# A change to a kernel

A Trainium2 kernel in raw Bass. Each change is traced through the code before it is run; then its result is given, and at the end why.

## The inputs

From the reference program:

~~~python
D_MODEL = 2048
BATCH = 1
SEQ = 256
DEPTH = 2
D_FOURIER = D_MODEL // 2
FOURIER_GROUPS = 8
FOURIER_GROUP_DIM = D_FOURIER // FOURIER_GROUPS
V_HEAD_DIM = 128
D_ATTN = D_MODEL // 2
N_HEADS = D_ATTN // V_HEAD_DIM
QK_NOPE_DIM = 128
QK_ROPE_DIM = 64
QK_HEAD_DIM = QK_NOPE_DIM + QK_ROPE_DIM
Q_LORA_RANK = D_MODEL // 4
KV_LORA_RANK = D_MODEL // 8
D_MIX = D_FOURIER + D_ATTN
IN_SPLITS = (D_FOURIER, D_FOURIER, Q_LORA_RANK, KV_LORA_RANK, QK_ROPE_DIM, D_ATTN)
D_IN = sum(IN_SPLITS)
ROPE_THETA = 10000.0
Q_BLOCK = 128
NORM_EPS = 1e-6
DEEPNORM_ALPHA = (2 * DEPTH) ** 0.25
DEEPNORM_BETA = (8 * DEPTH) ** -0.25
EPS = 1e-6
POOL_WINDOWS = (2, 4, 8, 16)
POOL_GROUPS = len(POOL_WINDOWS)
POOL_WIDTH = D_MODEL // 2
POOL_GC = POOL_WIDTH // POOL_GROUPS
DSA_HEADS = 16
DSA_HEAD_DIM = 64
DSA_WIDTH = DSA_HEADS * DSA_HEAD_DIM
IDX_HEADS = 16
IDX_DIM = 64
DSA_MAX_TOPK = 256
SWA_Q_HEADS = 32
SWA_KV_HEADS = 4
SWA_HEAD_DIM = 64
SWA_WIDTH = SWA_Q_HEADS * SWA_HEAD_DIM
def setup_inputs(seed=0):
    out = dict(first_inputs(seed))
    for name, value in second_inputs(seed + 1).items():
        if name != "x":
            out[name + "_2"] = value
    return out
def setup_inputs(seed=0):
    import zlib
    import numpy as np
    out = dict(_drawn_inputs(seed))
    spreads = {}
    factors = {'b_ada': 4.751,
     'q_norm': 8.0,
     'w_q_b': 3.031,
     'kv_norm': 8.0,
     'even_norm_2': 3.85,
     'even_pool_scale_2': 8.0,
     'even_q_gain_2': 8.0,
     'even_k_gain_2': 8.0,
     'odd_norm_2': 8.0,
     'odd_q_gain_2': 8.0,
     'odd_k_gain_2': 8.0,
     'odd_sinks_2': 34.63}
    for name, (base, spread) in spreads.items():
        noise = np.random.default_rng([zlib.crc32(name.encode()), seed]).standard_normal(out[name].shape)
        drawn = base * np.exp(spread * noise) if base else spread * noise
        out[name] = jnp.asarray(drawn.astype(out[name].dtype))
    for name, factor in factors.items():
        out[name] = (out[name] * factor).astype(out[name].dtype)
    return out
~~~

## The kernel

This version passes the check below. Parts that the changes do not touch are left out, as marked.

~~~python
import math
from collections import Counter
from contextlib import ExitStack
import numpy as np
import concourse.bass as bass
from concourse import mybir
F32 = mybir.dt.float32
F32R = mybir.dt.float32r
I32 = mybir.dt.int32
ALU = mybir.AluOpType
ACT = mybir.ActivationFunctionType
AX = mybir.AxisListType
D = 2048
S = 256
KT = D // 128
# ... lines 16 to 21 left out
NSTG = 9
EXTRA = 9
NSPLIT = 4
# ... lines 25 to 27 left out
QT, QR, KN, VV, KR, UU, PP, PT, LAT, FM = 0, 2048, 3072, 5120, 7168, 7424, 9472, 10496, 11520, 13056
RAW, SQ = 3072, 4608
# ... lines 30 to 33 left out
PLACE = dict(qn=16, kvn=24, ps=28, en=36, on=52, even_q_gain_2=68, even_k_gain_2=69, odd_q_gain_2=70, odd_k_gain_2=71)
# ... lines 35 to 37 left out
        self.free = [(b, ()) for b in bufs]
    def get(self):
        return self.free.pop(0)
    def put(self, b, *signals):
        self.free.append((b, signals))
class Plan:
# ... lines 44 to 47 left out
        self.jobs = []
        self.banks = Free([0, 1])
        self.pairs = Free([0, 1, 2])
        self.tmps = Free([0, 1])
        self.his = Free(range(NSPLIT))
# ... lines 53 to 73 left out
        self.ar = ()
        self.mm_last = self.ln_in = self.later = self.pool_mm = self.toep = None
        self.ss = None
    def tick(self, name, by=1):
        self.count[name] += by
        return (name, self.count[name])
    def step(self, kind, **s):
        self.order.append((kind, s))
        return s
# ... lines 83 to 118 left out
    def prep(self, job):
        slot, free = self.stgs.get()
        while not self.starting and slot >= NSTG:
            self.retired.extend(free)
            slot, free = self.stgs.get()
        job["slot"] = slot
        ld = self.tick(f"landed{slot}", 16 * len(job["src"]))
        job["ld"] = ld
        self.step("load", slot=slot, src=job["src"], free=free)
        if job["mode"] == "split":
            hi, hfree = self.his.get()
            job["hi"] = hi
            a, b = self.tick("hi"), self.tick("lo")
            self.step("split", slot=slot, n=job["n"], hi=hi, ld=ld, hfree=hfree, hi_done=a)
            job["split"] = b
        elif job["mode"] == "ada":
            job["dve"](job)
    def run(self):
        n = len(self.jobs)
        held, weights = [], 0
        for i in range(n + AHEAD):
            job = self.jobs[i] if i < n else dict(mode=None)
            fill = job["mode"] in ("split", "raw", None)
            if weights == AHEAD and fill:
                j = next(x for x in held if x["mode"] in ("split", "raw"))
                if j.get("first"):
                    j["first"]()
            if i < n:
                if job.get("last_chunk"):
                    self.starting = False
                self.prep(job)
                held.append(job)
            weights += fill
            if 2 <= i < n + 2 and self.jobs[i - 2]["mode"] == "pe":
                self.jobs[i - 2]["mm"](self.jobs[i - 2])
            while weights > AHEAD or self.starting and len(held) > AHEAD:
                j = held.pop(0)
                if j.get("pre"):
                    j["pre"]()
                if j.get("mm") and j["mode"] != "pe":
# ... lines 159 to 161 left out
                if j["mode"] in ("split", "raw"):
# ... lines 163 to 165 left out
    def group(self, cols, units, post, pre=None, late=None):
        g = {}
        n = sum(c[2] for c in cols)
        for q in range(8):
            src, at = [], 0
            for (w, c0, m) in cols:
                src.append((at, m, w, 2 * q, c0))
                at += m
            def body(job, q=q):
                if q == 0:
                    g["pair"], g["free"] = self.pairs.get()
                tok = self.tick("mm")
                self.step("mm", q=q, pair=g["pair"], free=g["free"] if q == 0 else (), split=job["split"],
                          hi=job["hi"], slot=job["slot"], units=units, h=[self.h[2 * q], self.h[2 * q + 1]],
                          h_hi=[self.h_hi[2 * q], self.h_hi[2 * q + 1]] if job.get("fresh") else None)
                self.his.put(job["hi"], tok)
                self.stgs.put(job["slot"], tok)
                g["mm"] = tok
                self.mm_last = tok
# ... lines 185 to 189 left out
                    self.pair_put(g["pair"], *free)
            self.jobs.append(dict(mode="split", src=src, n=n, mm=body, pre=pre if q == 0 else late if q == 3 else None,
                                  post=done if q == 7 else None))
    def direct(self, nk, src, units, base, post, Tk, pre=None):
        g = {}
        nq = nk // 2
        for q in range(nq):
            def body(job, q=q):
                free = ()
# ... lines 199 to 212 stand in the diff
        per = 1024 // n
        for q in range(KT // per):
            def body(job, q=q):
                free = ()
                if q == 0:
                    st["a"], free = self.accs.get()
                    st["t"] = [None, None]
                prev = list(st["t"])
                for i in range(per):
                    st["t"][i] = self.tick("ada")
                self.step("ada", slot=job["slot"], per=per, n=n, q=q, a=st["a"], free=free, prev=prev, ld=job["ld"])
                self.stgs.put(job["slot"], st["t"][per - 1])
            def fin():
                f = c0 // 128
                acc = st["t"][per - 1]
                mm = None
                if c0 < 2 * D:
# ... lines 230 to 232 left out
                    self.step("ada_col", bank=b, free=fr, n=n, per=per, a=st["a"], acc=acc, mm=mm, f=f, o=48 * l + f,
                              add=c0 >= D, mod_free=self.mod_free)
                    for g in range(n // 512):
                        self.mod[l, c0 // 512 + g] = u
                    self.banks.put(b, u)
                else:
                    for g in range(n // 512):
                        b, fr = self.now(self.banks)
                        mm, u = self.tick("ada_mm"), self.tick("gate_row")
                        gg = c0 // 512 + g - 8
# ... lines 243 to 247 left out
            src = (0, n, f"w_ada{l}", per * q, c0)
            out.append(dict(mode="ada", src=[src], n=n, dve=body, post=fin if q == KT // per - 1 else None))
        return out
    def ada_pe(self, g):
        st, out = {}, []
        for q in range(KT // 2):
            for half in range(2):
                def body(job, q=q, half=half):
                    if half == 0:
                        st["shift"] = job
# ... lines 258 to 262 left out
                    self.step("adap", q=q, bank=st["bank"], free=st["free"] if q == 0 else (),
                              slots=[other["slot"], job["slot"]], ld=[other["ld"], job["ld"]])
                    self.stgs.put(other["slot"], mm)
                    self.stgs.put(job["slot"], mm)
                    st["mm"] = mm
                    if q == KT // 2 - 1:
# ... lines 269 to 272 left out
                src = (0, 512, "w_ada0", 2 * q, half * D + g * 512)
                out.append(dict(mode="pe", src=[src], n=512, mm=body))
# ... lines 275 to 282 left out
    def transposed(self, how, l, qs):
        for q in qs:
# ... lines 285 to 288 left out
            a, hh, c = self.tick("tr_even" if q % 2 == 0 else "tr_odd"), self.tick("h_hi"), self.tick("h_lo")
            self.h_hi[2 * q] = self.h_hi[2 * q + 1] = hh
            need = [t for k in (2 * q, 2 * q + 1) for t in (self.mod[l, 4 + k // 4], self.mod[l, k // 4])] if how == "mod" else []
            self.step("trans", q=q, how=how, bank=b, free=fr, src=toks, mm=mm, tmp=i, tfree=ifree, need=need, aff=a,
                      hh=hh, h_free=self.h_free)
# ... lines 294 to 311 left out
    def post_norm(self, l):
        tk = [self.tick("post_norm") for _ in range(4)]
        s = dict(l=l, ln=self.ln_in, x=self.x[1, 3], mv=self.small(4), v=self.small(2), y=self.small(2), t=self.small(2),
                 z_free=self.z_free, out=tk)
# ... lines 316 to 322 left out
        self.ar = (tk[3],)
# ... lines 324 to 344 left out
    def y_split(self, qs, last):
        c = None
        for q in qs:
            hh, c = self.tick("h_hi"), self.tick("h_lo")
# ... lines 349 to 353 left out
        self.pbuf.free = [f for f in self.pbuf.free if f[0] != 3]
        self.later()
        c = self.y_split((6, 7), None)
        self.z_free = c
# ... lines 358 to 396 left out
    def mla(self, l):
        w = f"w_in{l}"
        Tk, arf = {}, []
# ... lines 400 to 403 left out
        def raw_post(first, n):
            def post(pair, mm):
                free = []
                if l == 0 and first == 0:
                    arf.extend(self.retired)
                    arf.extend(t for slot, toks in self.stgs.free for t in toks if slot >= NSTG)
                for b in range(n):
                    c, a = self.tick("raw"), self.tick("raw_sq")
                    self.step("raw_out", pair=pair, b=b, o=(first + b) * S, mm=mm, free=tuple(arf), raw=c)
                    Tk["sq", first + b], Tk["raw", first + b] = a, c
                    free += [c]
                if first == 4:
                    a = self.tick("kr_out")
                    self.step("kr_out", pair=pair, mm=mm, free=tuple(arf))
                    free.append(a)
# ... lines 419 to 435 left out
        def latents():
# ... lines 437 to 444 left out
            ry = self.tick("lat_y")
            yield
            i, ifree = yield from self.take(self.tmps)
            d = self.tick("lat_diag")
            self.step("lat_diag", tmp=i, tfree=ifree, y=y, ry=ry)
            yield
            yield
            yield
            m2 = self.tick("lat_bc")
# ... lines 454 to 463 stand in the diff
        def u_post(j):
            def post(pair, mm):
                a = self.tick("u_out")
                self.step("u_out", pair=pair, mm=mm, j=j, free=tuple(arf))
                Tk["u", j] = a
                for g in range(4 * j, 4 * j + 4):
                    self.start(fourier(g))
                return [a]
            return post
# ... lines 473 to 503 left out
        def need_lat():
            self.drain(lambda: "lat" in Tk and "kr" in Tk)
# ... lines 506 to 515 left out
        def q_src(q, g):
            at, out = 0, []
            for o, n in ((0, 128), (192, 128), (128, 64), (320, 64)):
                out.append((at, n, f"w_q_b{l}", 2 * q, g * 384 + o))
                at += n
            return out
        for g in range(4):
            self.direct(4, lambda q, g=g: q_src(q, g), UQ, 0, q_post(g), Tk, pre=need_lat)
        def kv_post(g):
            def post(pair, mm):
                a, c = self.tick("k_out"), self.tick("v_out")
                self.step("kv_out", pair=pair, mm=mm, g=g, free=tuple(arf), lat=Tk["lat"])
# ... lines 528 to 534 left out
        for g in range(4):
            self.direct(2, lambda q, g=g: [(0, 512, f"w_kv_b{l}", 2 * q, g * 512)], UKV, 4, kv_post(g), Tk)
# ... lines 537 to 587 left out
    def softmax_heads(self, kind, h, Tk, qtok, ktok, ttok, rq, mask, zb):
# ... lines 589 to 591 left out
        mm = self.tick("sm_mm")
        self.step("sm_mm", layer=kind, h=h, banks=[b0, b1], free=[f0, f1], q=qtok, k=ktok)
        yield
        L, nm, nmx, ss, es, ex, d = ([None, None] for _ in range(7))
# ... lines 596 to 627 left out
        mm = self.tick("sv_mm")
# ... lines 629 to 638 left out
        mm = None
# ... lines 640 to 662 left out
    def k_norm(self, parts, sq, raw, gq, gk, Tk, second=False):
# ... lines 664 to 692 left out
    def even(self):
        w = "even_w_in"
        Tk, arf = {}, []
# ... lines 696 to 727 left out
        def scores():
            last = None
            while ("k", 0) not in Tk or "iw" not in Tk:
                yield
            for h in range(0, 16, 2):
# ... lines 733 to 736 left out
                L, a = [None, None], [None, None]
# ... lines 738 to 743 left out
                for n in range(2):
# ... lines 745 to 747 left out
                    last = c
# ... lines 749 to 806 left out
        Tk, arf, tm = {}, [], {}
# ... lines 808 to 843 left out
    def interleave(self, n0, extra, n1, some):
        body = self.jobs[n0:]
# ... lines 846 to 875 left out
    def whole(self):
# ... lines 877 to 879 left out
        first, rest = self.jobs[0:24], self.jobs[24:]
# ... lines 881 to 916 left out
        self.jobs[6]["pre"] = setup_bias
        self.jobs[14]["pre"] = setup
        n0 = len(self.jobs)
        self.jobs.extend(rest)
        self.w_out(0, "w_out0")
        ex = []
        for c0 in (2 * D, 2 * D + 1024):
            ex += self.ada(0, c0, 1024)
        for c0 in (0, 1024, D, D + 1024):
            ex += self.ada(1, c0, 1024)
# ... lines 927 to 933 left out
        for c0 in (2 * D, 2 * D + 1024):
            ex += self.ada(1, c0, 1024)
# ... lines 936 to 950 left out
def unit(kind, bk, off, c0, n=128, t=0):
    return dict(kind=kind, bk=bk, off=off, c0=c0, n=n, t=t)
# ... lines 953 to 960 left out
    def wait_ge(self, signal):
        if signal is None:
            return
        name, v = signal
        if self.passed.get(name, 0) < v:
            self.passed[name] = v
            self.eng.wait_ge(SEM[name], v)
# ... lines 968 to 970 left out
SEM = {}
def build(nc, A):
    with ExitStack() as ctx:
        def sb(name, shape, dt=F32):
            return ctx.enter_context(nc.sbuf_tensor(name, shape, dt))
# ... lines 976 to 980 left out
        SEM.clear()
        for n in names:
            SEM[n] = ctx.enter_context(nc.semaphore(n))
        with ExitStack() as same:
            stg = [same.enter_context(nc.sbuf_tensor(f"stg{i}", [128, 2, 512], F32)) for i in range(NSTG)]
            AR = same.enter_context(nc.sbuf_tensor("AR", [128, 14080], F32))
        wlo = [sb(f"wlo{i}", [128, 2, 512], F32R) for i in range(NSTG)]
        ARL = sb("ARL", [128, 14080], F32R)
        whi = [sb(f"whi{i}", [128, 2, 512], F32R) for i in range(NSPLIT)]
# ... lines 990 to 996 stand in the diff
        for whole, tiles in ((AR, stg), (ARL, wlo)):
            tiles += [whole[:, 3072 + i * 1024:4096 + i * 1024].rearrange("p (k n) -> p k n", k=2) for i in range(EXTRA)]
        RX = sb("RX", [128, 768])
        CZ = RX[:, 0:512].rearrange("p (k n) -> p k n", k=16)
        IDN = sb("IDN", [128, 128])
        ONE = sb("ONE", [128, 128])
        ROT = sb("ROT", [128, 128])
        SWP = sb("SWP", [128, 128])
        HLF = sb("HLF", [128, 192])
        TRI = sb("TRI", [128, 128])
        COS = sb("COS", [128, S])
        SIN = sb("SIN", [128, S])
        CSS = sb("CSS", [128, 2, 256])
        CF = sb("CF", [128, 2, 128])
        ROWS = sb("ROWS", [80, 128])
        VEC = sb("VEC", [128, 80])
        BRW = sb("BRW", [96, 128])
        BCL = sb("BCL", [128, 96])
        CA = sb("CA", [128, 16])
        MOD = sb("MOD", [128, 32])
        IB = sb("IB", [128, 3])
        INVF, BLK = IB[:, 0:1], IB[:, 1:3]
        STA = sb("STA", [128, 2, 4, 6])
        SM = sb("SM", [128, 512])
        RIW = sb("RIW", [128, 144])
        SNK = sb("SNK", [128, 32])
        SS2 = sb("SS2", [128, 8])
        PM = [ctx.enter_context(nc.psum_tensor(f"PM{i}", [128, 512], F32)) for i in range(4)]
        PB = [ctx.enter_context(nc.psum_tensor(f"PB{i}", [128, 512], F32)) for i in range(4)]
        PM += PB[2:4]
        scr = nc.dram_tensor("r_scratch", [64, 384], F32, kind="Internal").ap()
        cst = A["consts"]
        XN = Z[:, :, :].rearrange("p k s -> p (k s)").rearrange("p (t n) -> p t n", t=2)
# ... lines 1030 to 1035 left out
        def ar(o, n):
            return AR[:, o:o + n]
        def sm(o, n):
            return SM[:, o:o + n]
        def bcast(ap, n):
            return bass.AP(ap.tensor, ap.offset, [list(ap.ap[0]), [0, n]])
# ... lines 1042 to 1045 left out
        def staged(s, i):
            t = stg[s["slot"]]
            return t[:, i, :] if s["per"] == 2 else t[:, :, :].rearrange("p k n -> p (k n)")
        def pbuf(i):
            return RX[:, 0:512] if i == 2 else ar(LAT if i == 3 else PP + 512 * i, 512)
# ... lines 1051 to 1069 left out
        def sync(e):
# ... lines 1071 to 1075 left out
            for kind, s in plan.order:
                if kind == "load":
                    slot = s["slot"]
                    q.wait_all(s["free"])
                    for (at, n, w, k, c0) in s["src"]:
                        if n <= 512:
                            dst = stg[slot][:, :, at:at + n]
                            src = weights[w][k * 128:(k + 2) * 128, c0:c0 + n].rearrange("(k p) n -> p k n", p=128)
                        else:
                            dst = stg[slot][:, :, :].rearrange("p k n -> p (k n)")
                            src = weights[w][k * 128:(k + 1) * 128, c0:c0 + n]
                        e.dma_start(dst, src).then_inc(SEM[f"landed{slot}"], 16)
            q.wait_ge(("out_landed", 128))
            q.wait_ge(("scr_landed", 32))
        def gpsimd(e):
            q = Queue(e)
            e.dma_start(BRW[:, :], A["b_ada"].rearrange("l (b p) -> (l b) p", p=128)).then_inc(SEM["brw_landed"], 16)
            for dst, src in (
# ... lines 1094 to 1097 left out
                e.dma_start(dst, src).then_inc(SEM["const_landed"], 16)
            for place, n, src in (("qn", 8, A["q_norm"]), ("kvn", 4, A["kv_norm"]), ("ps", 8, A["even_pool_scale_2"]),
                                  ("en", 16, A["even_norm_2"]), ("on", 16, A["odd_norm_2"])):
                at = PLACE[place]
                e.dma_start(ROWS[at:at + n, :], src.rearrange("l (b p) -> (l b) p", p=128)).then_inc(SEM["rows_landed"], 16)
            for name in ("even_q_gain_2", "even_k_gain_2", "odd_q_gain_2", "odd_k_gain_2"):
                at = PLACE[name]
                for h in range(2):
                    src = cst[0:1, 4608:4672] if name.startswith("even") and h == 0 else A[name]
                    e.dma_start(ROWS[at:at + 1, 64 * h:64 * h + 64], src).then_inc(SEM["rows_landed"], 16)
            e.dma_start(AR[0:1, 512:768].bitcast(I32), A["positions"]).then_inc(SEM["pos_landed"], 16)
            e.dma_start(AR[0:32, 384:416], A["rel_bias_2"]).then_inc(SEM["rel_landed"], 16)
            e.dma_start(SNK[:, :], bass.AP(A["odd_sinks_2"].tensor, 0, [[0, 128], [1, 32]])).then_inc(SEM["rel_landed"], 16)
            def toeplitz(dst, h0, n):
                src = bass.AP(scr.tensor, h0 * 384, [[1, 128], [384, n], [1, 256]])
                e.dma_start(dst.rearrange("p (h j) -> p h j", h=n), src).then_inc(SEM["toep_landed"], 16)
            for kind, s in plan.order:
# ... lines 1115 to 1123 left out
                elif kind == "ln_load":
                    q.wait_ge(s["scores"])
                    for o, v in ((0, A["ln_g"]), (D, A["ln_b"])):
                        src = bass.AP(v.tensor, s["l"] * D, [[0, 128], [1, D]])
                        e.dma_start(ar(o, D), src).then_inc(SEM["ln_landed"], 16)
# ... lines 1129 to 1147 left out
        def tensor(e):
# ... lines 1149 to 1151 left out
            def mm(out, l, r, start, stop):
                return e.matmul(out, l, r, start=start, stop=stop, skip_group_check=True)
            for kind, s in plan.order:
                if "bank" in s and kind != "setup":
                    B = PB[s["bank"]]
                if kind == "mm":
                    q.wait_all(s["free"])
                    q.wait_ge(s["split"])
                    H, L = whi[s["hi"]], wlo[s["slot"]]
                    ins = None
                    for kk in range(2) if s["h_hi"] else ():
                        k = 2 * s["q"] + kk
                        q.wait_ge(s["h_hi"][kk])
                        opened = set()
                        for u in s["units"]:
                            b = PM[2 * s["pair"] + u["bk"]]
                            first = k == 0 and u["bk"] not in opened
                            opened.add(u["bk"])
                            for W in (H, L):
                                w = W[:, kk, u["c0"]:u["c0"] + u["n"]]
                                if u["kind"] == "A":
                                    mm(b[0:u["n"], u["off"]:u["off"] + S], w, Hh[:, k, :], first and W is H, False)
                                else:
                                    tk = slice(u["t"] * 128, u["t"] * 128 + 128)
                                    mm(b[:, u["off"]:u["off"] + u["n"]], Hh[:, k, tk], w, first and W is H, False)
                    for kk in range(2) if s["h_hi"] else ():
                        k = 2 * s["q"] + kk
                        q.wait_ge(s["h"][kk])
                        for u in s["units"]:
                            b = PM[2 * s["pair"] + u["bk"]]
                            w = H[:, kk, u["c0"]:u["c0"] + u["n"]]
                            if u["kind"] == "A":
                                ins = mm(b[0:u["n"], u["off"]:u["off"] + S], w, Hl[:, k, :], False, k == KT - 1)
                            else:
                                tk = slice(u["t"] * 128, u["t"] * 128 + 128)
                                ins = mm(b[:, u["off"]:u["off"] + u["n"]], Hl[:, k, tk], w, False, k == KT - 1)
                    for kk in () if s["h_hi"] else range(2):
                        k = 2 * s["q"] + kk
                        q.wait_ge(s["h"][kk])
                        opened = set()
                        for u in s["units"]:
                            b = PM[2 * s["pair"] + u["bk"]]
                            first = k == 0 and u["bk"] not in opened
                            opened.add(u["bk"])
                            wh, wl = (W[:, kk, u["c0"]:u["c0"] + u["n"]] for W in (H, L))
                            if u["kind"] == "A":
                                out = b[0:u["n"], u["off"]:u["off"] + S]
                                mm(out, wh, Hh[:, k, :], first, False)
                                mm(out, wh, Hl[:, k, :], False, False)
                                ins = mm(out, wl, Hh[:, k, :], False, k == KT - 1)
                            else:
                                out = b[:, u["off"]:u["off"] + u["n"]]
                                tk = slice(u["t"] * 128, u["t"] * 128 + 128)
                                mm(out, Hh[:, k, tk], wh, first, False)
                                mm(out, Hh[:, k, tk], wl, False, False)
                                ins = mm(out, Hl[:, k, tk], wh, False, k == KT - 1)
# ... lines 1208 to 1216 stand in the diff
                        opened = set()
                        for u in s["units"]:
# ... lines 1219 to 1232 stand in the diff
                    q.wait_ge(("cz", 1))
                    for half in range(2):
                        q.wait_ge(s["ld"][half])
                    for i in range(2):
                        k = 2 * s["q"] + i
                        for half in range(2):
                            o = 64 * half + 32 * i
                            ins = mm(B[o:o + 32, :], CZ[:, k, :], stg[s["slots"][half]][:, i, :], s["q"] == 0, s["q"] == KT // 2 - 1)
                    ins.then_inc(SEM["adap_mm"], 1)
                elif kind == "adap_col":
# ... lines 1243 to 1245 left out
                    x = acc_of(dict(a=s["a"], n=512), 0)
# ... lines 1247 to 1288 left out
                elif kind == "trans":
                    q.wait_all(s["free"])
                    q.wait_ge(c_in)
                    for kk in range(2):
                        for t in range(2):
                            k = 2 * s["q"] + kk
                            q.wait_ge(s["src"][t])
                            ins = e.transpose(B[:, kk * S + t * 128:kk * S + t * 128 + 128],
# ... lines 1297 to 1303 left out
                elif kind == "lat_sum":
# ... lines 1305 to 1307 left out
                    for (first, nb, col) in ((0, 4, 0), (4, 2, 2)):
                        for t in range(2):
                            for k in range(nb):
                                q.wait_ge(s["sq"][first + k])
                                ins = mm(B[:, col + t:col + t + 1], ar(SQ + (first + k) * S + t * 128, 128), ONE[:, 0:1],
# ... lines 1313 to 1393 left out
                elif kind == "smt_mm":
                    q.wait_ge(s["d"])
                    q.wait_all(s["free"])
                    L = rbuf(s["buf"])
# ... lines 1398 to 1462 left out
        def scalar(e):
# ... lines 1464 to 1466 left out
            def act(out, x, f=ACT.Copy, **k):
                return e.activation(out, x, f, **k)
            for kind, s in plan.order:
# ... lines 1470 to 1473 left out
                if kind == "split":
                    q.wait_ge(s["ld"])
                    q.wait_all(s["hfree"])
                    n = s["n"]
                    act(whi[s["hi"]][:, :, 0:n], stg[s["slot"]][:, :, 0:n]).then_inc(SEM["hi"], 1)
                elif kind == "adap_out":
                    q.wait_ge(s["mm"])
                    q.wait_all(s["free"])
                    act(acc_of(dict(a=s["a"], n=512), 0), B[:, :]).then_inc(SEM["adap_out"], 1)
# ... lines 1483 to 1491 left out
                elif kind == "trans":
                    if s["q"] % 2:
# ... lines 1494 to 1496 left out
                        for kk in range(2):
                            k = 2 * s["q"] + kk
                            out, pin = TMP[s["tmp"]][:, kk * S:(kk + 1) * S], B[:, kk * S:(kk + 1) * S]
                            if s["how"] == "mod":
                                ins = act(out, pin, ACT.Identity, bias=MOD[:, k:k + 1], scale=MOD[:, 16 + k:17 + k])
                            else:
                                q.wait_ge(vec)
                                o = PLACE[s["how"]] + k
                                ins = act(out, pin, scale=VEC[:, o:o + 1])
                        ins.then_inc(SEM["tr_odd"], 1)
                    if s["q"] == 0:
# ... lines 1508 to 1510 left out
                        for k in range(2):
# ... lines 1512 to 1514 left out
                            else:
                                q.wait_ge(vec)
                                o = PLACE[s["how"]] + k
                                ins = act(Hh[:, k, :], pin, scale=VEC[:, o:o + 1])
# ... lines 1519 to 1523 left out
                elif kind == "xn":
                    cols = slice(512 * s["c"], 512 * s["c"] + 512)
                    q.wait_ge(s["ready"])
                    q.wait_ge(s["z_free"])
# ... lines 1528 to 1532 left out
                elif kind == "post_norm" and s["l"] == 0:
                    q.wait_ge(s["z_free"])
                    q.wait_ge(s["out"][1])
                    act(XN[:, 0, :], X[:, 0, :], accum_out=sm(s["sum"], 1)).then_inc(SEM["pn_sum"], 1)
                    q.wait_ge(s["summed"])
                    act(sm(s["nm"], 1), sm(s["sum"], 1), scale=-1.0 / D).then_inc(SEM["pn_mean"], 1)
                    q.wait_ge(s["mean"])
                    act(XN[:, 0, :], X[:, 0, :], ACT.Square, bias=sm(s["nm"], 1), accum_out=sm(s["sq"], 1)).then_inc(SEM["pn_sq"], 1)
                elif kind == "post_norm":
                    q.wait_ge(s["z_free"])
# ... lines 1543 to 1550 left out
                elif kind == "y_split":
                    sl = slice(2 * s["q"], 2 * s["q"] + 2)
                    q.wait_all(s["y"])
                    q.wait_ge(s["last"])
                    act(Hh[:, sl, :], Z[:, sl, :]).then_inc(SEM["h_hi"], 1)
                elif kind == "out" and s["l"] == 2:
                    t, g = s["t"], s["g"]
                    q.wait_ge(s["done"])
                    q.wait_all(s["tfree"])
                    act(TMP[s["tmp"]][:, :], X[:, t, g * 512:(g + 1) * 512], ACT.Square,
                        accum_out=SS2[:, 4 * t + g:4 * t + g + 1]).then_inc(SEM["sumsq"], 1)
# ... lines 1562 to 1567 stand in the diff
                    act(ar(KR, S), P1[:, 0:S]).then_inc(SEM["kr_out"], 1)
                elif kind == "u_out":
                    q.wait_ge(s["mm"])
                    q.wait_all(s["free"])
                    for t in range(2):
                        ins = act(ar(UU + t * 1024 + s["j"] * 512, 512), (P0, P1)[t][:, :])
                    ins.then_inc(SEM["u_out"], 1)
                elif kind == "fs":
                    q.wait_ge(s["mm"])
# ... lines 1577 to 1582 left out
                elif kind == "fw":
                    q.wait_ge(s["mm"])
                    q.wait_ge(s["zw"])
                    act(Z[:, s["g"], 0:129], B[:, 0:129]).then_inc(SEM["fw"], 1)
# ... lines 1587 to 1592 left out
                elif kind == "kv_out":
                    q.wait_ge(s["mm"])
                    q.wait_all(s["free"])
                    q.wait_ge(s["lat"])
# ... lines 1597 to 1610 left out
                elif kind == "av":
                    q.wait_ge(s["mm"])
                    q.wait_ge(s["zw"])
                    act(Z[:, 8 + s["h"], :], B[:, 0:S]).then_inc(SEM["av"], 1)
                elif kind == "sm_exp":
                    q.wait_ge(s["nmx"])
                    L = rbuf(s["buf"])
                    for (o, n, t) in ((0, 128, 0), (128, 256, 1)):
                        ins = act(L[:, o:o + n], L[:, o:o + n], ACT.Exp, bias=sm(s["nm"] + t, 1), accum_out=sm(s["ss"] + t, 1))
# ... lines 1620 to 1627 left out
                elif kind == "sv":
                    q.wait_ge(s["mm"])
                    q.wait_ge(s["zw"])
                    act(Z[:, s["zb"], :], B[:, 0:S]).then_inc(SEM["sv"], 1)
                elif kind == "qsq":
                    q.wait_ge(s["q"])
                    q.wait_all(s["bfree"])
                    act(ar(SQ2 + s["buf"] * 512, S), ar(s["src"], S), ACT.Square).then_inc(SEM["qsq"], 1)
# ... lines 1636 to 1673 left out
        def vector(e):
# ... lines 1675 to 1680 left out
            def stt(out, in0, scalar, in1, op0, op1):
                return e.scalar_tensor_tensor(out=out, in0=in0, scalar=scalar, in1=in1, op0=op0, op1=op1)
            def rsqrt(v, y, t, ready, last="ve"):
                q.wait_ge(ready)
                a = seen(e.tensor_scalar(y.bitcast(I32), v.bitcast(I32), -0.5, 1597463007.0, ALU.mult, ALU.add))
                for i in range(3):
# ... lines 1687 to 1692 left out
                    if i == 2 and last != "ve":
                        ins.then_inc(SEM[last], 1)
# ... lines 1695 to 1705 left out
            def setup(s):
                b1, b2, b3 = (PB[b] for b in s["bank"])
                q.wait_ge(("set_mm", 1))
                e.tensor_copy(VEC[:, 0:NV], b1[:, 0:NV]).then_inc(SEM["vec"], 1)
# ... lines 1710 to 1742 left out
            for kind, s in plan.order:
# ... lines 1744 to 1747 left out
                if kind == "split":
                    n = s["n"]
                    q.wait_ge(s["hi_done"])
                    q.wait_ge(s["ld"])
                    e.tensor_tensor(wlo[s["slot"]][:, :, 0:n], stg[s["slot"]][:, :, 0:n], whi[s["hi"]][:, :, 0:n].bitcast(F32),
                                    ALU.subtract).then_inc(SEM["lo"], 1)
                elif kind == "ada":
                    q.wait_ge(s["ld"])
# ... lines 1756 to 1790 left out
                elif kind == "trans":
                    T = TMP[s["tmp"]]
                    if s["q"] % 2 == 0:
                        q.wait_ge(s["mm"])
                        if s["q"] == 0:
                            q.wait_ge(s["hh"])
# ... lines 1797 to 1809 left out
                    q.wait_ge(s["hh"])
                    q.wait_ge(s["aff"])
                    q.wait_ge(s["h_free"])
                    e.tensor_tensor(Hl[:, sl, :], two(T[:, :]), Hh[:, sl, :].bitcast(F32), ALU.subtract).then_inc(SEM["h_lo"], 1)
                elif kind == "ln":
# ... lines 1815 to 1831 left out
                    stt(sm(s["nb"], 1), mv[:, 2:3], -1.0, y[:, 1:2], ALU.mult, ALU.mult).then_inc(SEM["nb"], 1)
# ... lines 1833 to 1840 left out
                elif kind == "xn":
# ... lines 1842 to 1844 left out
                    q.wait_ge(s["z_free"])
                    if s["how"] == "rms":
                        ins = e.tensor_scalar(out, x, y, None, ALU.mult)
                    elif s["nm"] is None:
                        ins = e.tensor_scalar(out, x, sm(s["mv"], 1), y, ALU.subtract, ALU.mult)
# ... lines 1850 to 1852 left out
                elif kind == "post_norm":
# ... lines 1854 to 1856 left out
                    for t in range(2):
                        q.wait_ge(a)
                        b = seen(stt(X[:, t, :], X[:, t, :], mv[:, 2 * t:2 * t + 1], ar(0, D), ALU.subtract, ALU.mult))
                        q.wait_ge(b)
                        for o in (0, 1024):
                            x = X[:, t, o:o + 1024]
                            stt(x, x, y[:, t:t + 1], ar(D + o, 1024), ALU.mult, ALU.add).then_inc(SEM["post_norm"], 1)
                elif kind == "gate":
                    pb, T, b0 = (P0, P1)[s["j"]], TMP[s["tmp"]], s["b0"]
                    zz = Z[:, b0:b0 + 2, :].rearrange("p k n -> p (k n)")
                    q.wait_ge(s["th"])
                    stt(T[:, :], T[:, :], 1.0, pb[:, :], ALU.add, ALU.mult).then_inc(SEM["gate_in"], 1)
                    q.wait_ge(s["pr"])
                    q.wait_all(s["z"])
                    stt(zz, T[:, :], 0.5, zz, ALU.mult, ALU.mult).then_inc(SEM["gate_y"], 1)
                elif kind == "y_split":
                    sl = slice(2 * s["q"], 2 * s["q"] + 2)
                    q.wait_ge(s["hh"])
                    q.wait_ge(s["last"])
                    q.wait_all(s["y"])
                    e.tensor_tensor(Hl[:, sl, :], Z[:, sl, :], Hh[:, sl, :].bitcast(F32), ALU.subtract).then_inc(SEM["h_lo"], 1)
                elif kind == "out":
# ... lines 1879 to 1881 left out
                    if s["l"] < 2:
# ... lines 1883 to 1888 left out
                        stt(x, x, ALPHA, T[:, :], ALU.mult, ALU.add).then_inc(SEM["out_x"], 1)
                        q.wait_ge(s["sum"])
# ... lines 1891 to 1893 left out
                elif kind == "raw_out":
# ... lines 1895 to 1897 left out
                    e.tensor_copy(ar(RAW + s["o"], S), (P0, P1)[b // 2][:, (b % 2) * S:(b % 2 + 1) * S]).then_inc(SEM["raw"], 1)
# ... lines 1899 to 1917 left out
                    q.wait_ge(const)
                    q.wait_all(s["tfree"])
                    for c in range(4):
                        ins = e.tensor_scalar(TMP[s["tmp"]][:, c * 128:(c + 1) * 128], IDN[:, :], y[:, c:c + 1], None, ALU.mult)
                    ins.then_inc(SEM["lat_diag"], 1)
                elif kind == "lat":
                    q.wait_ge(s["mm"])
                    q.wait_ge(vec)
                    for k in range(6):
# ... lines 1927 to 1934 stand in the diff
                    a = seen(e.tensor_tensor(Z[:, g, 129:256], Z[:, g, 127:0:-1], B[:, 255:128:-1], ALU.subtract))
                    q.wait_ge(a)
                    e.tensor_tensor(Z[:, g, 1:128], Z[:, g, 1:128], B[:, 129:256], ALU.add).then_inc(SEM["fw_z"], 1)
                elif kind == "q_out":
                    q.wait_ge(s["mm"])
                    q.wait_all(s["free"])
                    e.tensor_copy(ar(QR + s["g"] * S, S), P1[:, 0:S]).then_inc(SEM["qr_out"], 1)
                elif kind == "kv_out":
                    q.wait_ge(s["mm"])
                    q.wait_all(s["free"])
                    q.wait_ge(s["lat"])
# ... lines 1946 to 1961 left out
                elif kind == "sm_max":
                    h, layer, L = s["h"], s["layer"], rbuf(s["buf"])
# ... lines 1964 to 1968 left out
                    for (o, n, t, j0) in ((0, 128, 0, 128), (128, 256, 1, 0)):
                        ins = stt(L[:, o:o + n], B[:, o:o + n], rinv_of(layer, h, t), tr[:, j0:j0 + n], ALU.mult, ALU.add)
# ... lines 1971 to 1973 left out
                    if s["mask"]:
                        q.wait_ge(a)
                        q.wait_ge(s["mask"])
                        a = seen(e.tensor_tensor(L, L, ar(MSK, 384), ALU.add))
                    q.wait_ge(a)
                    a = seen(e.tensor_reduce(m, L.rearrange("p (k n) -> p k n", k=3), AX.X, ALU.max))
# ... lines 1980 to 1989 left out
                elif kind == "sm_prob":
                    L, ss = rbuf(s["buf"]), sm(s["ss"], 2)
# ... lines 1992 to 1997 left out
                    for (o, n, t) in ((0, 128, 0), (128, 256, 1)):
                        ins = e.tensor_scalar(L[:, o:o + n], L[:, o:o + n], sm(s["ri"] + t, 1), None, ALU.mult)
# ... lines 2000 to 2025 left out
                elif kind == "kn":
                    k, g1, g2 = ar(s["ko"], S), s["g1"], s["g2"]
                    q.wait_ge(s["mm"])
                    q.wait_ge(s["raw"])
# ... lines 2030 to 2032 left out
                    e.tensor_scalar(k, k, VEC[:, g2:g2 + 1], None, ALU.mult).then_inc(SEM["kn"], 1)
# ... lines 2034 to 2043 left out
                elif kind == "idx_acc":
                    h, L, acc = s["h"], rbuf(s["buf"]), ar(SCO, 384)
                    q.wait_ge(s["a"])
                    q.wait_ge(s["iw"])
                    q.wait_ge(s["last"])
# ... lines 2049 to 2056 left out
                elif kind == "top_tri":
                    q.wait_ge(s["last"])
# ... lines 2059 to 2164 left out
~~~

## The check

Each version is built for the chip and then run in the instruction-level simulator with its race detector on. The run must end, and the outputs must be finite and agree with the reference within bounds. A version can fail by a data race, a semaphore race, a deadlock, NaN or inf, wrong values, a read of memory that it has not written, or a refusal by the build. The simulator fills memory that was never written with NaN and refuses most reads of bytes that still belong to an earlier tile.

## Change 1, to the kernel above

~~~diff
--- before.py
+++ after.py
@@ -199,14 +199,15 @@
                 if q == 0:
                     g["pair"], free = self.pairs.get()
                 tok = self.tick("mm")
-                self.step("direct", q=q, nk=nk, pair=g["pair"], free=free, ld=job["ld"], lat=Tk["lat"], slot=job["slot"],
-                          units=units, base=base)
+                self.step("direct", q=q, nk=nk, pair=g["pair"], free=free, split=job["split"], lat=Tk["lat"], hi=job["hi"],
+                          slot=job["slot"], units=units, base=base)
+                self.his.put(job["hi"], tok)
                 self.stgs.put(job["slot"], tok)
                 g["mm"] = tok
             def done():
                 free = post(g["pair"], g["mm"])
                 self.pair_put(g["pair"], *free)
-            self.jobs.append(dict(mode="raw", src=src(q), n=src(q)[0][1], mm=body, pre=pre if q == 0 else None,
+            self.jobs.append(dict(mode="split", src=src(q), n=sum(x[1] for x in src(q)), mm=body, pre=pre if q == 0 else None,
                                   post=done if q == nq - 1 else None))
     def ada(self, l, c0, n):
         st, out = {}, []
@@ -454,10 +455,10 @@
             self.step("lat_bc", bank=b, tmp=i, d=d)
             self.tmps.put(i, m2)
             yield
-            self.step("lat", l=l, bank=b, mm=m2, raw=[Tk["raw", k] for k in range(6)])
-            c = self.tick("lat")
-            self.banks.put(b, c)
-            Tk["lat"] = c
+            a, hh = self.tick("lat", 6), self.tick("lat_hi", 6)
+            self.step("lat", l=l, bank=b, mm=m2, raw=[Tk["raw", k] for k in range(6)], lat=a, hh=hh, z_free=self.z_free)
+            self.banks.put(b, a)
+            Tk["lat"] = self.tick("lat_lo", 2)
         self.group([(w, 2048, 512)], A4, raw_post(0, 4))
         self.group([(w, 2560, 320), (w, 2816, 64)], [unit("A", 0, 0, 0), unit("A", 0, S, 128), unit("A", 1, 0, 256)],
                    raw_post(4, 2))
@@ -990,7 +991,9 @@
         X = sb("X", [128, 2, D])
         Hh = sb("Hh", [128, KT, S], F32R)
         Hl = sb("Hl", [128, KT, S], F32R)
-        Z = sb("Z", [128, KT, S])
+        with ExitStack() as same:
+            Z = same.enter_context(nc.sbuf_tensor("Z", [128, KT, S], F32))
+        ZL = sb("ZL", [128, KT, S], F32R)
         GT = sb("GT", [128, D])
         AC = sb("AC", [128, D])
         TMP = [sb(f"TMP{i}", [128, 512]) for i in range(2)]
@@ -1208,9 +1211,9 @@
                     ins.then_inc(SEM["mm"], 1)
                 elif kind == "direct":
                     q.wait_all(s["free"])
-                    q.wait_ge(s["ld"])
+                    q.wait_ge(s["split"])
                     q.wait_ge(s["lat"])
-                    W = stg[s["slot"]]
+                    H, L = whi[s["hi"]], wlo[s["slot"]]
                     ins = None
                     for kk in range(2):
                         k = 2 * s["q"] + kk
@@ -1219,14 +1222,21 @@
                             b = PM[2 * s["pair"] + u["bk"]]
                             first = k == 0 and u["bk"] not in opened
                             opened.add(u["bk"])
-                            x = ar(LAT + (s["base"] + k) * S, S)
-                            a = W[:, kk, u["c0"]:u["c0"] + 128]
+                            at = s["base"] + k
+                            xh, xl = ARL[:, LAT + at * S:LAT + (at + 1) * S], ZL[:, 10 + at, :]
+                            wh, wl = (W[:, kk, u["c0"]:u["c0"] + 128] for W in (H, L))
+                            out = b[:, u["off"]:u["off"] + 256]
+                            last = k == s["nk"] - 1
                             if u["kind"] == "A":
-                                ins = mm(b[:, u["off"]:u["off"] + S], a, x, first, k == s["nk"] - 1)
+                                mm(out, wh, xh, first, False)
+                                mm(out, wh, xl, False, False)
+                                ins = mm(out, wl, xh, False, last)
                             else:
-                                a = bass.AP(a.tensor, a.offset, [list(a.ap[0]), [256, 2], [1, 128]])
-                                ins = mm(b[:, u["off"]:u["off"] + 256], x[:, u["t"] * 128:u["t"] * 128 + 128], a,
-                                         first, k == s["nk"] - 1)
+                                wh, wl = (bass.AP(a.tensor, a.offset, [list(a.ap[0]), [256, 2], [1, 128]]) for a in (wh, wl))
+                                xh, xl = (x[:, u["t"] * 128:u["t"] * 128 + 128] for x in (xh, xl))
+                                mm(out, xh, wh, first, False)
+                                mm(out, xh, wl, False, False)
+                                ins = mm(out, xl, wh, False, last)
                     ins.then_inc(SEM["mm"], 1)
                 elif kind == "adap":
                     q.wait_all(s["free"])
@@ -1562,6 +1572,10 @@
                 elif kind == "raw_out":
                     q.wait_ge(s["raw"])
                     act(ar(SQ + s["o"], S), ar(RAW + s["o"], S), ACT.Square).then_inc(SEM["raw_sq"], 1)
+                elif kind == "lat":
+                    for k in range(6):
+                        q.wait_ge((s["lat"][0], s["lat"][1] - 5 + k))
+                        act(ARL[:, LAT + k * S:LAT + (k + 1) * S], ar(RAW + k * S, S)).then_inc(SEM["lat_hi"], 1)
                 elif kind == "kr_out":
                     q.wait_ge(s["mm"])
                     q.wait_all(s["free"])
@@ -1927,8 +1941,15 @@
                         g = PLACE["qn"] + 4 * s["l"] + k if k < 4 else PLACE["kvn"] + 2 * s["l"] + k - 4
                         o = 0 if k < 4 else S
                         q.wait_ge(s["raw"][k])
-                        ins = stt(ar(LAT + k * S, S), ar(RAW + k * S, S), VEC[:, g:g + 1], B[:, o:o + S], ALU.mult, ALU.mult)
-                    ins.then_inc(SEM["lat"], 1)
+                        stt(ar(RAW + k * S, S), ar(RAW + k * S, S), VEC[:, g:g + 1], B[:, o:o + S], ALU.mult, ALU.mult).then_inc(
+                            SEM["lat"], 1)
+                    q.wait_ge(s["lat"])
+                    q.wait_ge(s["z_free"])
+                    for k, n in ((0, 4), (4, 2)):
+                        q.wait_ge((s["hh"][0], s["hh"][1] - (2 if k == 0 else 0)))
+                        e.tensor_tensor(ZL[:, 10 + k:10 + k + n, :], ar(RAW + k * S, n * S).rearrange("p (k s) -> p k s", k=n),
+                                        ARL[:, LAT + k * S:LAT + (k + n) * S].bitcast(F32).rearrange("p (k s) -> p k s", k=n),
+                                        ALU.subtract).then_inc(SEM["lat_lo"], 1)
                 elif kind == "fw":
                     g = s["g"]
                     q.wait_ge(s["fw"])
~~~

### Trace

**1. Hunks in order.**
- `direct`: jobs go from mode `"raw"` to `"split"`. They take a `whi` buffer, carry `split` and `hi`, return `hi` with the `mm` token, and set `n` to the sum of the pieces.
- `latents`: one `lat` tick becomes `lat` +6, `lat_hi` +6 and `lat_lo` +2. `Tk["lat"]` is now the `lat_lo` token.
- `build`: `Z` is allocated in a closed stack, then `ZL` (F32R) with the same shape.
- tensor `direct`: three F32R products from `whi`, `wlo`, `ARL[LAT..]` and `ZL[10+at]`.
- scalar: new `lat` branch, RAW to ARL.
- vector `lat`: scales RAW in place, then writes the low parts to `ZL[10..15]`.

**2. Job shapes.** `q_src` gives pieces 128, 128, 64, 64, so n = 384 at offsets 0, 128, 256, 320. `ld` is ticked 16*4 = 64, matching four DMAs each incrementing by 16. For kv, n = 512 with one DMA. The split covers `[:, :, 0:n]`. Does a unit read a column outside it? The kv "B" view takes two runs of 128 at stride 256. From c0 = 128 it ends at 128+256+128 = 512, inside n. The q units' definitions are left out. The loaded width is 384, and all of it is now split.

**3. Supply of `whi`.** Could `self.his.get()` pop from an empty list with NSPLIT = 4? `weights` counted raw and split alike, and the main groups are already runs of eight consecutive split jobs. A run of direct splits holds no more at once than those runs do, and `self.his.put(job["hi"], tok)` returns each buffer.

**4. Deadlock over `hfree`.** ACT's split for a later direct job waits on the `mm` of an earlier one. That `mm` waits on `lat_lo`, which needs ACT's `lat` branch. Could ACT reach the split first? The `mm` token enters `his` only inside a direct body. The first q body of each group runs after `pre=need_lat`, which drains until `"lat" in Tk`, and that key is set after `self.step("lat", ...)`. So any split waiting on a direct `mm` stands later in `plan.order` than the `lat` step.

**5. Counts inside `lat`.** Layer 0: a = ("lat", 6), hh = ("lat_hi", 6), lo = 2. Vector increments `lat` once per k.
- ACT waits 6-5+0 = 1 for k = 0, 4 for k = 3, and 6 for k = 5.
- Vector waits `lat` 6, then `lat_hi` 6-2 = 4 before subtracting blocks 0..3, then 6 for blocks 4, 5.
- Two subtracts give `lat_lo` 2, which PE waits for.

Layer 1 gives 7..12, 10 and 12, and 4. Each semaphore has one incrementing engine, and ACT and DVE are strict FIFO, so no intermediate value can be met by a different increment. Neither engine waits on something behind itself: ACT's six copies need only vector's first six operations, already issued.

**6. In-place RAW.** The squares `act(ar(SQ + ...), ar(RAW + ...))` read RAW on ACT. Might vector overwrite it first? Vector waits for `lat_bc`, which waits `d` (`lat_diag`). The diagonals use the statistics from `lat_sum`, whose `q.wait_ge(s["sq"][first + k])` covers six squares. After the scaling, RAW is read by ACT and by the subtracts. KN (3072..5120) overlaps RAW (3072..4608), and `kv_out` on both engines has `q.wait_ge(s["lat"])`. That is now `lat_lo`, which follows both readers.

**7. High parts at LAT.** ACT now writes 11520..13056 where vector wrote before. Starting slot 17 covers 11264..12288. `raw_out` passes `free=tuple(arf)`, gathered from retired tokens. Its waiting lines on vector are left out, but the `raw` token precedes `lat` and ACT waits on `lat`, so the ordering carries over. Layer 0's direct readers of LAT lie many semaphore steps before layer 1's `lat`.

**8. Aliasing of Z.** Is ZL at Z's address? `stg`/`AR` and `wlo`/`ARL` use the same idiom: the stack closes and an equal-sized allocation follows. Z is 16*256*4 = 16384 bytes per partition and ZL equals it, so total space is unchanged.

**9. Earlier users of Z.** `XN` is a view of Z, and its t = 1 half is blocks 8..15. Could the low parts overwrite rows still being transposed? The RAW values come from `mm` that waited for h of all 16 k, each after its transpose, so `lat` lies behind every XN read. The previous layer's `y_split` is covered by `q.wait_ge(s["z_free"])`, which returns at once for None.

**10. Later users of Z.** The sharp question is `act(Z[:, 8 + s["h"], :], ...)`, since heads 2..7 write blocks 10..15 while direct products may still read ZL.
- q products (base 0, nk 4) read blocks 10..13. All four q groups precede the kv groups in the job list.
- kv products (base 4, nk 2) read blocks 14, 15.
- A kv group of 512 columns holds K and V for two heads. Head 2 needs kv group 1, behind all q products; it writes block 10.
- Heads 2..5 write 10..13, already past their last reader.
- Head 6 writes block 14 and needs group 3, the last reader of 14 and 15. Head 7 writes 15 likewise.

Matmuls complete in program order, and the K and V data dependence carries that through semaphores. `fw` uses blocks 0..7 only. The body of `fs` is left out.

**11. Operands.** Both matmul operands are F32R. ARL is written by ACT in F32R, ZL by DVE in F32R, and weights are as in `mm`. Shapes: xh [128,256], `wh` [128,128], out [128,256]. The subtract's three operands are [128,4,256], then [128,2,256], all in SBUF. The generator rebinding `wh, wl = (... for a in (wh, wl))` evaluates its source tuple first, so it is sound.

**12. PSUM flags.** Only the first of three products carries `first`, and only for a bank's first unit at k = 0. The second unit in that bank finds its bits clear and overwrites, then accumulates. The Trainium skill, "PSUM — Partial Sum Buffer", describes this idiom for groups in disjoint columns.

**13. Values.** hi*hi + hi*lo + lo*hi drops only lo*lo, as in the main projections. Bank release by `a` is enough, because only the six scalings read B.

**14. Names.** Creation of `lat_hi` and `lat_lo` depends on left-out lines around `names`; `landed{slot}` is also a ticked name. No verdict rests there.

**15. Weighing.** The riskiest new access is the low part in `ZL[10..15]` against the head outputs. The head-to-group dependence closes it, and the start is closed by the `raw` chain and `z_free`. No printed line yields a fault. The forecast is a pass, with residual risk in hidden users of Z or LAT.

Verdict before the run: it passes the check (chance of passing: 86 in 100).

### Result

The version passed the check. It also gave the right result on a Trainium2 chip.

## Why change 1 passed

A near version read memory that it had not written, or went out of bounds:

~~~text
RuntimeError: Attempt to read data for sbuf tensor wlo8 (id: 24) accessed memory that's potentially conflicting with
  - stg8 (line 986, 
~~~

From that version to this one:

~~~diff
--- before.py
+++ after.py
@@ -208,5 +208,5 @@
                 free = post(g["pair"], g["mm"])
                 self.pair_put(g["pair"], *free)
-            self.jobs.append(dict(mode="split", src=src(q), n=src(q)[0][1], mm=body, pre=pre if q == 0 else None,
+            self.jobs.append(dict(mode="split", src=src(q), n=sum(x[1] for x in src(q)), mm=body, pre=pre if q == 0 else None,
                                   post=done if q == nq - 1 else None))
     def ada(self, l, c0, n):
~~~

The easiest place to break was the split width of the direct weights. `q_src` lists pieces of 128, 128, 64 and 64 columns, so 384 columns of `stg` land. Both `act(whi[...][:, :, 0:n], ...)` and the subtract into `wlo[...][:, :, 0:n]` cover only `n` columns. `n=sum(x[1] for x in src(q))` makes n 384, so every loaded column gets a high and a low part before `q.wait_ge(s["split"])` lets TensorE read.

The near version had `n=src(q)[0][1]`, which is 128 for the q jobs. Columns 128 to 383 then received no low part under the `wlo` name, while units with columns past 128 still read them. `wlo` is allocated over the closed `stg` tensors, so those bytes still belonged to `stg`: the message names `wlo8` against `stg8`. The kv jobs, with one piece of 512, had the right n either way, so the read is likely one of a q job. The rule comes from the check's statement and the message. In the passing kernel before the change the same expression was harmless, because `direct` used mode `"raw"` and read `stg` itself, with no split.

The trace in hindsight. The forecast was right. Step 2 decided it: 128+128+64+64 = 384 columns loaded and split, and 512 for kv. Step 10 closes the other main risk: head 2 writes block 10 only after kv group 1, behind all q products, and head 6 writes block 14 only after group 3. Step 2 rested on left-out unit definitions, step 3 on the unprinted value of `AHEAD`, step 7 on left-out `raw_out` waits, step 10 on the body of `fs`, and step 14 on `names`. The pass settles that the new semaphores exist and that no left-out user of `Z` or `LAT` conflicts in the simulator. The chip run gave the right result too.

To carry over. When a job moves from reading its staged load to reading split copies laid over the same bytes, check that the split's width equals the sum of all loaded pieces, and that it covers every column the matmuls read.
